# A change to a kernel

A Trainium2 kernel in Tile for eight cores. Each change is traced through the code before it is run; then its result is given, and at the end why.

## The reference

~~~python
import jax, jax.numpy as jnp
from jax import lax
import numpy as np
D_MODEL = 1024
BATCH = 1
SEQ = 512
DEPTH = 1
CHUNK = 64
CONV_W = D_MODEL
CONV_A_K = 3
LRU_W = D_MODEL
LRU_HEADS = 8
LRU_BW = LRU_W // LRU_HEADS
CONV_B_K = 4
LRU_C = 8.0
D_FF = 4 * D_MODEL
N_MOD = 6
N_IN = 3 * CONV_W + 2 * LRU_W + 2 * D_MODEL
EPS = 1e-6
SPLITS = (CONV_W, 2 * CONV_W, 3 * CONV_W, 3 * CONV_W + LRU_W,
          3 * CONV_W + 2 * LRU_W, 3 * CONV_W + 2 * LRU_W + D_MODEL)
kernel_name = "hybrid_shortconv_rglru_sandwich_adaln"
def rms_norm(x, g):
    xf = x.astype(jnp.float32)
    y = xf * lax.rsqrt(jnp.mean(xf * xf, axis=-1, keepdims=True) + EPS)
    return (y * g.astype(jnp.float32)).astype(x.dtype)
def causal_dwconv(x, w, b):
    k_w = w.shape[0]
    s = x.shape[1]
    xp = jnp.pad(x, ((0, 0), (k_w - 1, 0), (0, 0)))
    y = b
    for k in range(k_w):
        y = y + xp[:, k:k + s, :] * w[k]
    return y
def block_diag_linear(x, w, b):
    bsz, s, _ = x.shape
    xh = x.reshape(bsz, s, LRU_HEADS, LRU_BW)
    y = jnp.einsum("bshi,hij->bshj", xh, w).reshape(bsz, s, LRU_W)
    return y + b
def _lin_combine(left, right):
    a1, b1 = left
    a2, b2 = right
    return a1 * a2, a2 * b1 + b2
def chunked_linear_scan(a, b):
    bsz, s, w = a.shape
    n = s // CHUNK
    a_c = a.reshape(bsz, n, CHUNK, w)
    b_c = b.reshape(bsz, n, CHUNK, w)
    a_cum, h_loc = lax.associative_scan(_lin_combine, (a_c, b_c), axis=2)
    def step(h_prev, inp):
        a_k, h_k = inp
        h_full = h_k + a_k * h_prev[:, None, :]
        return h_full[:, -1, :], h_full
    h0 = jnp.zeros((bsz, w), a.dtype)
    _, hs = lax.scan(step, h0, (jnp.swapaxes(a_cum, 0, 1), jnp.swapaxes(h_loc, 0, 1)))
    return jnp.swapaxes(hs, 0, 1).reshape(bsz, s, w)
def rg_lru(x, w_r, b_r, w_i, b_i, lam):
    xf = x.astype(jnp.float32)
    r = jax.nn.sigmoid(block_diag_linear(xf, w_r.astype(jnp.float32), b_r.astype(jnp.float32)))
    i = jax.nn.sigmoid(block_diag_linear(xf, w_i.astype(jnp.float32), b_i.astype(jnp.float32)))
    log_a = -LRU_C * r * jax.nn.softplus(-lam.astype(jnp.float32))
    a = jnp.exp(log_a)
    mult = jnp.sqrt(-jnp.expm1(2.0 * log_a))
    h = chunked_linear_scan(a, mult * (i * xf))
    return h.astype(x.dtype)
def hybrid_mixer(h, w_in, conv_a_w, conv_a_b, w_a_out, conv_b_w, conv_b_b,
                 w_gate_r, b_gate_r, w_gate_i, b_gate_i, lru_lambda, w_b_out, w_o):
    proj = h @ w_in
    b_a, c_a, v_a, x_b, g_b, u_a, u_b = jnp.split(proj, SPLITS, axis=-1)
    y_a = b_a * causal_dwconv(c_a * v_a, conv_a_w, conv_a_b)
    x_b = causal_dwconv(x_b, conv_b_w, conv_b_b)
    y_b = rg_lru(x_b, w_gate_r, b_gate_r, w_gate_i, b_gate_i, lru_lambda) * jax.nn.gelu(g_b)
    m = jax.nn.sigmoid(u_a) * (y_a @ w_a_out) + jax.nn.sigmoid(u_b) * (y_b @ w_b_out)
    return m @ w_o
def sq_relu_mlp(h, w_up, w_down):
    return jnp.square(jax.nn.relu(h @ w_up)) @ w_down
def setup_float32(seed: int = 0) -> dict:
    key = jax.random.key(0)
    ks = jax.random.split(key, 24)
    L, D = DEPTH, D_MODEL
    f32 = jnp.float32
    def nrm(k, shape, scale):
        return jax.random.normal(k, shape, f32) * scale
    u = jax.random.uniform(ks[15], (L, LRU_W), f32, 0.9, 0.999)
    return {
        "x": nrm(ks[0], (BATCH, SEQ, D), 1.0),
        "c": nrm(ks[1], (BATCH, D), 1.0),
        "w_mod": nrm(ks[2], (L, D, N_MOD * D), 0.5 * D ** -0.5),
        "b_mod": nrm(ks[3], (L, N_MOD * D), 0.02),
        "g_pre_mix": 1.0 + nrm(ks[4], (L, D), 0.02),
        "g_post_mix": 1.0 + nrm(ks[5], (L, D), 0.02),
        "w_in": nrm(ks[6], (L, D, N_IN), D ** -0.5),
        "conv_a_w": nrm(ks[7], (L, CONV_A_K, CONV_W), CONV_A_K ** -0.5),
        "conv_a_b": nrm(ks[8], (L, CONV_W), 0.02),
        "w_a_out": nrm(ks[9], (L, CONV_W, D), CONV_W ** -0.5),
        "conv_b_w": nrm(ks[10], (L, CONV_B_K, LRU_W), CONV_B_K ** -0.5),
        "conv_b_b": nrm(ks[11], (L, LRU_W), 0.02),
        "w_gate_r": nrm(ks[12], (L, LRU_HEADS, LRU_BW, LRU_BW), LRU_BW ** -0.5),
        "b_gate_r": nrm(ks[13], (L, LRU_W), 0.02),
        "w_gate_i": nrm(ks[14], (L, LRU_HEADS, LRU_BW, LRU_BW), LRU_BW ** -0.5),
        "b_gate_i": nrm(ks[16], (L, LRU_W), 0.02),
        "lru_lambda": jnp.log(u) - jnp.log1p(-u),
        "w_b_out": nrm(ks[17], (L, LRU_W, D), LRU_W ** -0.5),
        "w_o": nrm(ks[18], (L, D, D), D ** -0.5),
        "g_pre_mlp": 1.0 + nrm(ks[19], (L, D), 0.02),
        "g_post_mlp": 1.0 + nrm(ks[20], (L, D), 0.02),
        "w_mlp_up": nrm(ks[21], (L, D, D_FF), D ** -0.5),
        "w_mlp_down": nrm(ks[22], (L, D_FF, D), D_FF ** -0.5),
    }
def reference_float32(x, c, w_mod, b_mod, g_pre_mix, g_post_mix, w_in, conv_a_w, conv_a_b,
              w_a_out, conv_b_w, conv_b_b, w_gate_r, b_gate_r, w_gate_i, b_gate_i,
              lru_lambda, w_b_out, w_o, g_pre_mlp, g_post_mlp, w_mlp_up, w_mlp_down):
    c_act = jax.nn.silu(c)
    for l in range(DEPTH):
        mod = (c_act @ w_mod[l] + b_mod[l])[:, None, :]
        sh_m, sc_m, gt_m, sh_f, sc_f, gt_f = jnp.split(mod, N_MOD, axis=-1)
        h = rms_norm(x, g_pre_mix[l]) * (1.0 + sc_m) + sh_m
        y = hybrid_mixer(h, w_in[l], conv_a_w[l], conv_a_b[l], w_a_out[l],
                         conv_b_w[l], conv_b_b[l], w_gate_r[l], b_gate_r[l],
                         w_gate_i[l], b_gate_i[l], lru_lambda[l], w_b_out[l], w_o[l])
        x = x + gt_m * rms_norm(y, g_post_mix[l])
        h = rms_norm(x, g_pre_mlp[l]) * (1.0 + sc_f) + sh_f
        y = sq_relu_mlp(h, w_mlp_up[l], w_mlp_down[l])
        x = x + gt_f * rms_norm(y, g_post_mlp[l])
    return x
_drawn_inputs = setup_float32
def setup_float32(seed=0):
    import zlib
    import numpy as np
    out = dict(_drawn_inputs(seed))
    spreads = {}
    factors = {'g_pre_mix': 5.911,
     'g_post_mix': 8.0,
     'conv_a_b': 64.0,
     'conv_b_b': 64.0,
     'b_gate_r': 200.0,
     'b_gate_i': 200.0,
     'g_pre_mlp': 28.139,
     'g_post_mlp': 104.964}
    for name, (base, spread) in spreads.items():
        noise = np.random.default_rng([zlib.crc32(name.encode()), seed]).standard_normal(out[name].shape)
        drawn = base * np.exp(spread * noise) if base else spread * noise
        out[name] = __import__('jax').numpy.asarray(drawn.astype(out[name].dtype))
    for name, factor in factors.items():
        out[name] = (out[name] * factor).astype(out[name].dtype)
    return out
def setup_inputs():
    return {k: jnp.asarray(v).astype(jnp.bfloat16) for k, v in setup_float32(0).items()}
def reference(**inputs):
    out = reference_float32(**{k: v.astype(jnp.float32) for k, v in inputs.items()})
    return jax.tree.map(lambda v: v.astype(jnp.bfloat16), out)
~~~

## The kernel

This version passes the check below.

~~~python
from concourse import mybir
import concourse.bass as bass
from concourse.masks import make_identity
AX = ("core_a", "core_b", "hbm")
ACT = mybir.ActivationFunctionType
ALU = mybir.AluOpType
GROUPS = [list(range(8))]
def input_shard_spec():
    last2 = (None, AX)
    return {
        "c": (None, AX),
        "w_mod": (None, AX, None),
        "conv_a_w": (None, None, AX),
        "conv_a_b": last2,
        "conv_b_w": (None, None, AX),
        "conv_b_b": last2,
        "w_gate_r": (None, AX, None, None),
        "b_gate_r": last2,
        "w_gate_i": (None, AX, None, None),
        "b_gate_i": last2,
        "lru_lambda": last2,
        "w_a_out": (None, None, AX),
        "w_b_out": (None, None, AX),
        "w_mlp_up": (None, None, AX),
        "w_mlp_down": (None, AX, None),
    }
def kernel(tc, ins, outs):
    nc = tc.nc
    bf = mybir.dt.bfloat16
    f32 = mybir.dt.float32
    P = 128
    D = 1024
    S = 512
    K = 8
    T = 64
    EPS = 1e-6
    with tc.sbuf_pool(name="sb", bufs=1) as sb, tc.psum_pool(name="ps", bufs=8) as ps:
        def st(shape, dt, name, tag=None):
            return sb.tile(shape, dt, name=name, tag=tag or name)
        def bank(name, shape=None, dt=f32):
            return ps.tile(shape or [P, S], dt, name=name, tag="bank")
        held = {
            "modA": ("ya0", "ya1", "yb0", "yb1", "modB", "m0", "m1", "modC", "h20", "h21"),
            "m1": ("modD",),
            "h21": ("dn00", "dn01", "dn1a0", "dn1a1", "dn1b0", "dn1b1", "out0", "out1a", "out1b"),
        }
        def exchange(name, dst, src, sems=1, behind=None, **kw):
            with tc.collective(replica_groups=GROUPS, shared_outs=[dst], sems=sems, stream=name) as cc:
                r = cc.sems[0]
                inc = cc.remote_dma_broadcast_einops(dst, src, remote_sem=r, **kw)
                trigger = [one for one in nc.cur_bb.bb.instructions if "Trigger" in type(one).__name__][-1]
                cc.wait_inc(r, inc, acquire=[dst])
            if behind is not None:
                tc.add_manual_dep(trigger, behind.name,
                                  mybir.DependencyInfo(mybir.DependencyClass.NoSync, mybir.DependencyReason.SCHED_ONLY),
                                  reason="the later chunk's partial sums first")
            for other in held.pop(name, ()):
                tc.hold_ready_signals(GROUPS, trigger, stream=other)
            return trigger
        def after(load, producer):
            tc.add_manual_dep(load.ins, producer.ins.name,
                              mybir.DependencyInfo(mybir.DependencyClass.Sync, mybir.DependencyReason.DATA),
                              reason="load paced behind an exchange")
        with tc.manual_schedule(engines={mybir.EngineType.PE}):
            def order(later, earlier, reason):
                tc.add_manual_dep(later.ins, earlier.ins.name,
                                  mybir.DependencyInfo(mybir.DependencyClass.NoSync, mybir.DependencyReason.SCHED_ONLY),
                                  reason=reason)
            table = {"load": None, "since": []}
            def act_tables(name):
                load = nc.scalar.preload_act_table_set(name)
                for one in table["since"]:
                    order(load, one, "table set still in use")
                table["load"], table["since"] = load, []
            def act(*args, **kw):
                one = nc.scalar.activation(*args, **kw)
                order(one, table["load"], "table set")
                table["since"].append(one)
                return one
            last_load = [None]
            def load(out, in_, gate=None):
                one = nc.sync.dma_start(out=out, in_=in_)
                if last_load[0] is not None:
                    order(one, last_load[0], "load order")
                last_load[0] = one
                if gate is not None:
                    after(one, gate)
                return one
            LNEXP, GELUTANH = "natural_log_exp_and_others", "gelu_apprx_tanh_and_others"
            xt = st([P, 4, D], bf, "xt", "gath")
            def load_x(i):
                load(xt[:, i, :], ins["x"][0][i * P:(i + 1) * P, :])
            act_tables(LNEXP)
            load_x(0)
            cT = st([P, 1], bf, "cT")
            with tc.high_priority():
                nc.gpsimd.dma_start(out=cT[:], in_=ins["c"][0].rearrange("(p j) -> p j", j=1))
            wma = st([P, 2048], bf, "wma")
            load(wma[:], ins["w_mod"][0][:, 0:2048])
            for i in range(1, 4):
                load_x(i)
            pid = nc.sync.partition_id()
            ident = st([P, P], bf, "ident")
            with tc.high_priority():
                make_identity(nc, ident[:])
            w_in = ins["w_in"][0].rearrange("(k p) (s c) -> p k s c", p=P, s=7)
            seg_w = {}
            def load_seg(s, gate=None):
                w = st([P, K, P], bf, f"win{s}")
                seg_w[s] = w
                return load(w[:], w_in[:, :, s, bass.ds(pid * P, P)], gate)
            BA, CA, VA, XB, GB, UA, UB = range(7)
            load_seg(XB)
            class Rows:
                def __init__(self, name, items, gate=None):
                    self.tile = st([P, P], bf, name)
                    self.pos = {}
                    self.name = name
                    pos = 0
                    nc.vector.memset(self.tile[:], 0.0)
                    for item, n, eng in items:
                        src = ins[item][0]
                        src = src if len(src.shape) == 2 else src.rearrange("(t q) -> t q", q=P)
                        row = (load if eng is nc.sync else eng.dma_start)(self.tile[pos:pos + n, :], src)
                        if gate is not None:
                            after(row, gate)
                        self.pos[item] = pos
                        pos += n
                def columns(self):
                    pv = bank(self.name + "_ps", [P, P], bf)
                    nc.tensor.transpose(pv[:], self.tile[:], ident[:])
                    self.cols = st([P, P], f32, self.name + "_cols")
                    self.copied = nc.vector.tensor_copy(self.cols[:], pv[:])
                def __call__(self, item, i=0, n=1):
                    o = self.pos[item] + i
                    return self.cols[:, o:o + n]
            ra = Rows("ra", [("b_mod", 48, nc.scalar), ("g_pre_mix", 8, nc.scalar)])
            ones = st([P, P], bf, "ones")
            nc.vector.memset(ones[:], 1.0)
            epst = st([P, 1], f32, "epst")
            nc.vector.memset(epst[:], EPS)
            tiny = st([P, 1], f32, "tiny")
            nc.vector.memset(tiny[:], 1e-18)
            xb = st([P, S + 3], bf, "xb")
            nc.vector.memset(xb[:, 0:3], 0.0)
            cva = st([P, S + 2], bf, "cva")
            nc.vector.memset(cva[:, 0:2], 0.0)
            filler = st([P, S], bf, "filler")
            nc.vector.memset(filler[:], 0.5)
            C = T // 2
            count = {"0": C, "1a": C // 2, "1b": C // 2}
            spread = {one: st([P, 4 * (8 * n + 1)], bf, f"spread{one}") for one, n in count.items()}
            def spots(one, lo, hi):
                n = 8 * count[one]
                w = spread[one][:].rearrange("p (q z) -> p q z", z=n + 1)[:, lo:hi, 0:n]
                return w.rearrange("p q (a t w) -> p q a t w", a=2, w=4)[:, :, :, :, 0]
            ce = st([P, 1], f32, "ce")
            act(ce[:], cT[:], ACT.Exp, scale=-1.0)
            cd = st([P, 1], f32, "cd")
            nc.vector.tensor_scalar_add(cd[:], ce[:], 1.0)
            nc.vector.reciprocal(cd[:], cd[:])
            cact = st([P, 1], bf, "cact")
            nc.vector.tensor_mul(cact[:], cd[:], cT[:])
            mod = st([P, 48], f32, "mod")
            def mod_part(w, n, name):
                pm = bank(name + "_ps", [P, n])
                for t in range(n):
                    nc.tensor.matmul(pm[:, t:t + 1], w[:, t * P:(t + 1) * P], cact[:], start=True, stop=True)
                mine = st([P, n], f32, name + "_mine")
                sent = nc.vector.tensor_copy(mine[:], pm[:])
                got = st([P, 8, n], f32, name + "_got")
                trigger = exchange(name, got[:], mine[:], sems=16 if name == "modA" else 1, repeat="R p f -> S p R f")
                return got, sent, trigger
            def mod_sum(got, lo, n):
                first = nc.vector.tensor_reduce(mod[:, lo:lo + n], got[:].rearrange("p r f -> p f r"), axis=mybir.AxisListType.X, op=ALU.add)
                nc.vector.tensor_add(mod[:, lo:lo + n], mod[:, lo:lo + n], ra("b_mod", lo, n))
                return first
            scratch = bank("scratch")
            def warm(n):
                for _ in range(n):
                    nc.tensor.matmul(scratch[:], filler[:, 0:P], filler[:], start=True, stop=True)
            xn = st([P, 4, D], bf, "xn")
            ssx = st([P, 4, 2], f32, "ssx")
            rsx = st([P, 4], f32, "rsx")
            junk = st([P, D], bf, "junk")
            junk2 = st([P, D], bf, "junk2")
            pxT = [bank(f"pxT{j}", [P, 2, S], bf) for j in range(4)]
            done = {}
            def x_tile(i):
                F = 512
                ttr = nc.vector.tensor_tensor_reduce(out=junk2[:, F:], in0=xt[:, i, F:], in1=xt[:, i, F:], scale=1.0 / D, scalar=EPS, op0=ALU.mult,
                                               op1=ALU.add, accum_out=ssx[:, i, 1:2])
                if i == 1:
                    order(ttr, modA_sent, "modulation first")
                    order(ttr, ra.copied, "modulation first")
                sq = act(junk[:, 0:F], xt[:, i, 0:F], ACT.Square, accum_out=ssx[:, i, 0:1])
                if i >= 2:
                    order(sq, done[i - 1][0], "one tile after another")
                if i == 2:
                    order(sq, done[i - 1][1], "one tile after another")
                if i == 3:
                    order(ttr, done[1][2], "one tile after another")
                ln = act(rsx[:, i:i + 1], ssx[:, i, 0:1], ACT.Ln, bias=ssx[:, i, 1:2], scale=1.0 / D)
                ex = act(rsx[:, i:i + 1], rsx[:, i:i + 1], ACT.Exp, scale=-0.5)
                norm = nc.vector.tensor_scalar(xn[:, i, :], xt[:, i, :], rsx[:, i:i + 1], None, op0=ALU.mult)
                done[i] = (ln, ex, norm)
                for k in range(K):
                    nc.tensor.transpose(pxT[k // 2][:, k % 2, i * P:(i + 1) * P], xn[:, i, k * P:(k + 1) * P], ident[:])
                return norm
            ra.columns()
            rb = Rows("rb", [("conv_b_w", 4, nc.sync), ("conv_b_b", 1, nc.sync), ("lru_lambda", 1, nc.sync),
                             ("b_gate_r", 1, nc.sync), ("b_gate_i", 1, nc.sync)])
            with tc.high_priority():
                gotA, modA_sent, _ = mod_part(wma, 16, "modA")
            wgr = st([P, P], bf, "wgr")
            wgi = st([P, P], bf, "wgi")
            load_seg(GB, modA_sent)
            load(wgr[:], ins["w_gate_r"][0, 0])
            load(wgi[:], ins["w_gate_i"][0, 0])
            va_load = load_seg(CA)
            for s in (VA, BA, UA, UB):
                load_seg(s)
            xs = st([T, D], bf, "xs")
            for h in range(2):
                load(xs[h * C:(h + 1) * C, :], ins["x"][0][bass.ds(pid * C + h * 256, C), :])
            wao = st([P, K, P], bf, "wao")
            load(wao[:], ins["w_a_out"][0].rearrange("(p k) c -> p k c", k=K))
            wbo = st([P, K, P], bf, "wbo")
            load(wbo[:], ins["w_b_out"][0].rearrange("(p k) c -> p k c", k=K))
            wo = st([P, K, D], bf, "wo")
            wup = st([P, K, 512], bf, "wup")
            wo_src = ins["w_o"][0].rearrange("(k p) c -> p k c", p=P)
            def load_wo(lo, hi, gate=None):
                load(wo[:, lo:hi], wo_src[:, lo:hi], gate)
            wmod_part = {}
            def load_mod(name, lo, n, gate=None):
                w = st([P, n * P], bf, name)
                load(w[:], ins["w_mod"][0][:, lo * P:(lo + n) * P], gate)
                wmod_part[name] = w
            load_mod("wmB", 16, 8)
            load_wo(0, 2)
            x_tile(0)
            rc = Rows("rc", [("conv_a_w", 3, nc.gpsimd), ("conv_a_b", 1, nc.gpsimd), ("g_post_mix", 8, nc.gpsimd),
                             ("g_pre_mlp", 8, nc.gpsimd), ("g_post_mlp", 8, nc.gpsimd)], modA_sent)
            warm(5)
            for one in spread.values():
                nc.gpsimd.memset(one[:], 0.0)
            x_tile(1)
            vx = x_tile(2)
            after(va_load, vx)
            with tc.high_priority():
                mod_sum(gotA, 0, 16)
                g1 = st([P, K], f32, "g1")
                g1_done = nc.vector.scalar_tensor_tensor(g1[:], mod[:, 8:16], 1.0, ra("g_pre_mix", 0, 8), op0=ALU.add, op1=ALU.mult)
            hT = st([P, K, S], bf, "hT")
            def make_h():
                for k in range(K):
                    src = pxT[k // 2][:, k % 2, :]
                    if k in (2, 3, 6):
                        act(hT[:, k, :], src, ACT.Identity, bias=mod[:, k:k + 1], scale=g1[:, k:k + 1])
                    else:
                        nc.vector.tensor_scalar(hT[:, k, :], src, g1[:, k:k + 1], mod[:, k:k + 1], op0=ALU.mult, op1=ALU.add)
            x_tile(3)
            rb.columns()
            order(rb.copied, g1_done, "input first")
            make_h()
            KS = (0, 2, 1, 3, 4, 5, 6, 7)
            def proj(s, p=None, ks=KS):
                p = p or bank(f"proj{s}")
                for k in ks:
                    nc.tensor.matmul(p[:], seg_w[s][:, k, :], hT[:, k, :], start=k == KS[0], stop=k == KS[-1])
                return p
            pxb = proj(XB)
            nc.vector.tensor_copy(xb[:, 3:], pxb[:])
            diag_b = st([P, 4, P], bf, "diag_b")
            for t in range(4):
                dg = nc.vector.tensor_scalar_mul(diag_b[:, t, :], ident[:], rb("conv_b_w", t))
            lab = st([P, 1], f32, "lab")
            act(lab[:], rb("lru_lambda"), ACT.Abs)
            act(lab[:], lab[:], ACT.Exp, scale=-1.0)
            act(lab[:], lab[:], ACT.Ln, bias=1.0)
            lmx = st([P, 1], f32, "lmx")
            nc.gpsimd.tensor_scalar(lmx[:], rb("lru_lambda"), -1.0, 0.0, op0=ALU.mult, op1=ALU.max)
            csn = st([P, 1], f32, "csn")
            nc.gpsimd.tensor_add(csn[:], lab[:], lmx[:])
            nc.gpsimd.tensor_scalar_mul(csn[:], csn[:], -2.0)
            bgh = st([P, 2], f32, "bgh")
            nc.gpsimd.tensor_scalar_mul(bgh[:], rb("b_gate_r", 0, 2), 0.5)
            act_tables(GELUTANH)
            pgb = proj(GB, ks=KS[0:3])
            pcb = bank("pcb")
            for t in range(4):
                nc.tensor.matmul(pcb[:], diag_b[:, t, :], xb[:, t:t + S], start=t == 0, stop=t == 3)
            xc = st([P, S], bf, "xc")
            act(xc[:], pcb[:], ACT.Identity, bias=rb("conv_b_b"))
            proj(GB, pgb, KS[3:5])
            pgr = bank("pgr")
            nc.tensor.matmul(pgr[:], wgr[:], xc[:], start=True, stop=True)
            pgi = bank("pgi")
            nc.tensor.matmul(pgi[:], wgi[:], xc[:], start=True, stop=True)
            proj(GB, pgb, KS[5:8])
            tr = st([P, S], f32, "tr")
            act(tr[:], pgr[:], ACT.Tanh, bias=bgh[:, 0:1], scale=0.5)
            tn = st([P, S], f32, "tn")
            act(tn[:], tr[:], ACT.Tanh, bias=csn[:], scale=csn[:])
            ti = st([P, S], bf, "ti")
            act(ti[:], pgi[:], ACT.Tanh, bias=bgh[:, 1:2], scale=0.5)
            gg = st([P, S], bf, "gg")
            act(gg[:], pgb[:], ACT.Gelu_apprx_tanh)
            act_tables(LNEXP)
            ix = st([P, S], bf, "ix")
            ix_done = nc.vector.scalar_tensor_tensor(ix[:], ti[:], 1.0, xc[:], op0=ALU.add, op1=ALU.mult)
            a = st([P, S], f32, "a")
            csn2 = st([P, 1], f32, "csn2")
            nc.gpsimd.tensor_scalar_mul(csn2[:], csn[:], 2.0)
            H = S // 2
            HALF = [slice(h * H, (h + 1) * H) for h in range(2)]
            lm = st([P, S], f32, "lm")
            mul = st([P, S], bf, "mul")
            for c in HALF:
                one = act(a[:, c], tr[:, c], ACT.Exp, scale=csn2[:], bias=csn2[:])
                if c.start:
                    order(one, mul_done, "halves in turn")
                act(lm[:, c], tn[:, c], ACT.Ln, scale=-0.25, bias=tiny[:])
                mul_done = act(mul[:, c], lm[:, c], ACT.Exp, scale=0.5)
            act_tables(GELUTANH)
            bb = st([P, S], bf, "bb")
            hs = st([P, S], f32, "hs")
            yb = st([P, S], bf, "yb")
            def branch_b(h):
                c = HALF[h]
                one = nc.vector.scalar_tensor_tensor(bb[:, c], a[:, c], 1.0, ix[:, c], op0=ALU.add, op1=ALU.mult)
                if h:
                    order(one, cva_done, "halves in turn")
                nc.vector.tensor_mul(bb[:, c], mul[:, c], bb[:, c])
                nc.vector.tensor_tensor_scan(hs[:, c], a[:, c], bb[:, c], 0.0 if h == 0 else hs[:, H - 1:H], op0=ALU.mult, op1=ALU.add)
                done = nc.vector.tensor_mul(yb[:, c], hs[:, c], gg[:, c])
                return done
            ya = st([P, S], bf, "ya")
            def share(name, y, h, behind=None):
                t = st([P, K, H], bf, f"{name}_all{h}")
                exchange(f"{name}{h}", t[:], y[:, HALF[h]], behind=behind, repeat="R (q k) f -> S (R q) k f", sizes={"k": K})
                return t
            pca = proj(CA)
            ca = st([P, S], bf, "ca")
            order(nc.vector.tensor_copy(ca[:], pca[:]), ix_done, "scan first")
            rc.columns()
            diag = st([P, 3, P], bf, "diag")
            for t in range(3):
                nc.gpsimd.tensor_scalar_mul(diag[:, t, :], ident[:], rc("conv_a_w", t))
            pva = proj(VA)
            yb0_done = branch_b(0)
            yb_all = [share("yb", yb, 0)]
            cva_done = nc.vector.tensor_mul(cva[:, 2:], pva[:], ca[:])
            order(cva_done, yb0_done, "scan first")
            pba = proj(BA)
            ba = st([P, S], bf, "ba")
            for c in HALF:
                act(ba[:, c], pba[:, c], ACT.Copy)
            ya_all = []
            for h, c in enumerate(HALF):
                pcv = bank(f"pcv{h}", [P, H])
                for t in range(3):
                    nc.tensor.matmul(pcv[:], diag[:, t, :], cva[:, c.start + t:c.stop + t], start=t == 0, stop=t == 2)
                ya_done = nc.vector.scalar_tensor_tensor(ya[:, c], pcv[:], rc("conv_a_b"), ba[:, c], op0=ALU.add, op1=ALU.mult)
                if h == 0:
                    ya0_done = ya_done
                    ya_all.append(share("ya", ya, 0))
                    order(branch_b(1), ya0_done, "halves in turn")
            def proj_half(s, h):
                p = bank(f"proj{s}{h}", [P, H])
                for k in range(K):
                    nc.tensor.matmul(p[:], seg_w[s][:, k, :], hT[:, k, HALF[h]], start=k == 0, stop=k == K - 1)
                return p
            def mix_b(h, su):
                pb = bank(f"pb{h}", [P, H])
                for k in range(K):
                    nc.tensor.matmul(pb[:], wbo[:, k, :], yb_all[h][:, k, :], start=k == 0, stop=k == K - 1)
                mb = st([P, H], bf, f"mb{h}")
                nc.vector.tensor_mul(mb[:], pb[:], su[:])
                return mb
            def mix_a_mm(h, pa, ks):
                for k in ks:
                    nc.tensor.matmul(pa[:], wao[:, k, :], ya_all[h][:, k, :], start=k == 0, stop=k == K - 1)
            def mix_a(h, pa, su, mb):
                ma = st([P, H], bf, f"ma{h}")
                nc.vector.tensor_mul(ma[:], pa[:], su[:])
                mm = st([P, 8, C], bf, f"mm{h}")
                done = nc.vector.tensor_add(mm[:].rearrange("p s t -> p (s t)"), ma[:], mb[:])
                t = st([P, 8, C], bf, f"m_in{h}")
                sent = exchange(f"m{h}", t[:], mm[:], rearrange="R p S t -> S p R t")
                return t, done, sent
            def over_k(a):
                return a.unsqueeze(1).to_broadcast([P, K, C])
            def over_t(a):
                return a.unsqueeze(2).to_broadcast([P, K, C])
            m_in = [None, None]
            load_wo(2, 4)
            load_wo(4, 5)
            load_wo(5, 6, ya0_done)
            load_mod("wmC", 24, 16)
            load_wo(6, 8)
            gated = [None]
            def gate(s, h):
                pu = proj_half(s, h)
                tu = st([P, H], bf, f"tu{s}{h}")
                act(tu[:], pu[:], ACT.Tanh, scale=0.5)
                su = st([P, H], bf, f"su{s}{h}")
                gated[0] = nc.vector.tensor_scalar(su[:], tu[:], 0.5, 0.5, op0=ALU.mult, op1=ALU.add)
                return su
            sua0 = gate(UA, 0)
            sub0 = gate(UB, 0)
            pxo = bank("pxo", [P, K, T], bf)
            for k in range(K):
                nc.tensor.transpose(pxo[:, k, :], xs[:, k * P:(k + 1) * P], ident[0:T, 0:T])
            xT = st([P, 2, K, C], bf, "xT")
            nc.vector.tensor_copy(xT[:].rearrange("p h k t -> p k h t"), pxo[:].rearrange("p k (h t) -> p k h t", h=2))
            gotB, modB_sent, _ = mod_part(wmod_part["wmB"], 8, "modB")
            mb0 = mix_b(0, sub0)
            pa0 = bank("pa0", [P, H])
            mix_a_mm(0, pa0, range(K))
            m_in[0], m0_done, _ = mix_a(0, pa0, sua0, mb0)
            sua1 = gate(UA, 1)
            gotC, modC_sent, modC_trigger = mod_part(wmod_part["wmC"], 16, "modC")
            order(modC_sent, m0_done, "mixer first")
            ya_all.append(share("ya", ya, 1, modC_trigger))
            yb_all.append(share("yb", yb, 1, modC_trigger))
            def load_up(i, gate=None):
                load(wup[:, 2 * i:2 * i + 2], ins["w_mlp_up"][0].rearrange("(k p) c -> p k c", p=P)[:, 2 * i:2 * i + 2], gate)
            sub1 = gate(UB, 1)
            load_up(0, gated[0])
            for i in range(1, 4):
                load_up(i)
            act_tables(LNEXP)
            order(mod_sum(gotB, 16, 8), m0_done, "mixer first")
            ggm = st([P, K], f32, "ggm")
            nc.vector.tensor_mul(ggm[:], mod[:, 16:24], rc("g_post_mix", 0, 8))
            ggm_b = st([P, K, C], bf, "ggm_b")
            nc.vector.tensor_copy(ggm_b[:], over_t(ggm[:]))
            def out_proj(py, h, ks):
                for k in ks:
                    for d in range(K):
                        nc.tensor.matmul(py[:, d, :], wo[:, k, d * P:(d + 1) * P], m_in[h][:, k, :], start=k == 0 and d == 0, stop=k == K - 1 and d == K - 1)
            def sum_sq(sq, name):
                pss = bank(name + "_ss", [P, C])
                for k in range(K):
                    nc.tensor.matmul(pss[:], ones[:], sq[:, k, :], start=k == 0, stop=k == K - 1)
                return pss
            def rstd(pss, name):
                ln = st([P, C], f32, name + "_ln")
                act(ln[:], pss[:], ACT.Ln, bias=epst[:], scale=1.0 / D)
                rs = st([P, C], bf, name + "_rs")
                act(rs[:], ln[:], ACT.Exp, scale=-0.5)
                return rs
            def norm_a(h, py):
                sq2 = st([P, K, C], bf, f"sq2{h}")
                act(sq2[:], py[:], ACT.Square)
                yg = st([P, K, C], bf, f"yg{h}")
                nc.vector.tensor_mul(yg[:], py[:], ggm_b[:])
                return sq2, yg
            def norm_b(h, pss, yg):
                rs2 = rstd(pss, f"n2{h}")
                t2 = st([P, K, C], bf, f"t2{h}")
                nc.vector.tensor_mul(t2[:], yg[:], over_k(rs2[:]))
                x1 = st([P, K, C], bf, f"x1{h}")
                nc.vector.tensor_add(x1[:], t2[:], xT[:, h])
                sq3 = st([P, K, C], bf, f"sq3{h}")
                act(sq3[:], x1[:], ACT.Square)
                return x1, sq3
            def norm_c(h, pss, x1):
                xg = st([P, K, C], bf, f"xg{h}")
                nc.vector.tensor_mul(xg[:], x1[:], g2_b[:])
                rs3 = rstd(pss, f"n3{h}")
                t3 = st([P, K, C], bf, f"t3{h}")
                nc.vector.tensor_mul(t3[:], xg[:], over_k(rs3[:]))
                h2 = st([P, K, C], bf, f"h2{h}")
                done = nc.vector.tensor_add(h2[:], t3[:], sh_b[:])
                t = st([P, 8, K, C], bf, f"h2_all{h}")
                exchange(f"h2{h}", t[:], h2[:], repeat="R p k t -> S p R k t")
                return t, done
            py = [bank(f"py{h}", [P, K, C]) for h in range(2)]
            out_proj(py[0], 0, range(8))
            with tc.high_priority():
                sq2_0, yg_0 = norm_a(0, py[0])
            ss2_0 = sum_sq(sq2_0, "n20")
            with tc.high_priority():
                x1_0, sq3_0 = norm_b(0, ss2_0, yg_0)
            mod_sum(gotC, 24, 16)
            g2 = st([P, K], f32, "g2")
            nc.vector.scalar_tensor_tensor(g2[:], mod[:, 32:40], 1.0, rc("g_pre_mlp", 0, 8), op0=ALU.add, op1=ALU.mult)
            g2_b = st([P, K, C], bf, "g2_b")
            nc.vector.tensor_copy(g2_b[:], over_t(g2[:]))
            sh_b = st([P, K, C], bf, "sh_b")
            nc.vector.tensor_copy(sh_b[:], over_t(mod[:, 24:32]))
            ss3_0 = sum_sq(sq3_0, "n30")
            with tc.high_priority():
                h2_0, h2_done = norm_c(0, ss3_0, x1_0)
            pa1 = bank("pa1", [P, H])
            mb1 = mix_b(1, sub1)
            mix_a_mm(1, pa1, range(K))
            m_in[1], m1_done, _ = mix_a(1, pa1, sua1, mb1)
            h2_all = [h2_0]
            load_mod("wmD", 40, 8, m1_done)
            wdn = st([P, 4, D], bf, "wdn", "gath")
            for i in range(2):
                load(wdn[:, 2 * i:2 * i + 2], ins["w_mlp_down"][0].rearrange("(k p) c -> p k c", p=P)[:, 2 * i:2 * i + 2])
            N = 8 * C
            hid = [st([P, 4, N], bf, f"hid{c}") for c in range(2)]
            def up(c, f):
                p = bank(f"pup{c}{f}", [P, N])
                for k in range(K):
                    nc.tensor.matmul(p[:], wup[:, k, f * P:(f + 1) * P], h2_all[c][:, :, k, :], start=k == 0, stop=k == K - 1)
                r = st([P, N], f32, f"rl{f}")
                act(r[:], p[:], ACT.Relu)
                nc.vector.tensor_mul(hid[c][:, f, :], r[:], p[:])
            def tokens(t, one):
                if one == "0":
                    return t
                n = count[one]
                lo = n if one == "1b" else 0
                return t.rearrange("p (s t) -> p s t", t=C)[:, :, lo:lo + n]
            part, parts, sq4, x1t = {}, {}, {}, {}
            for one, n in count.items():
                part[one] = [st([P, 8, 4, n], bf, f"part{one}{j}") for j in range(2)]
                parts[one] = [st([P, 8, 4, n], bf, f"parts{one}{j}") for j in range(2)]
                sq4[one] = st([P, K, n, 4], bf, f"sq4{one}")
            def down(one, d, size, eng, p=None, fs=range(4)):
                n = count[one]
                c = int(one[0])
                p = p or bank(f"pdn{one}{d}", [P, size, 8 * n])
                for e in range(size):
                    for f in fs:
                        nc.tensor.matmul(p[:, e, :], wdn[:, f, (d + e) * P:(d + e + 1) * P], tokens(hid[c][:, f, :], one), start=e == 0 and f == 0, stop=e == size - 1 and f == 3)
                if fs[-1] < 3:
                    return p
                src = p[:].rearrange("p e (s t) -> p s e t", t=n)
                dst = part[one][d // 4][:, :, d % 4:d % 4 + size, :]
                if eng is nc.vector:
                    return nc.vector.tensor_copy(dst, src)
                return act(dst, src, ACT.Copy)
            def send(one, j):
                return exchange(f"dn{one}{j}", parts[one][j][:], part[one][j][:], rearrange="R p S k t -> S p R k t")
            def tail_reduce(one, j):
                n = count[one]
                py2 = bank(f"py2{one}{j}", [P, 4, n])
                for r in range(8):
                    nc.tensor.matmul(py2[:].rearrange("p k t -> p (k t)"), ident[:], parts[one][j][:, r].rearrange("p k t -> p (k t)"), start=r == 0, stop=r == 7)
                act(sq4[one][:, 4 * j:4 * j + 4], py2[:].unsqueeze(3).to_broadcast([P, 4, n, 4]), ACT.Square)
                scale = ggf[:, 4 * j:4 * j + 4].rearrange("p (q a) -> p q a", a=2).unsqueeze(3).to_broadcast([P, 2, 2, n])
                nc.vector.tensor_mul(spots(one, 2 * j, 2 * j + 2), py2[:].rearrange("p (q a) t -> p q a t", a=2), scale)
            def turn_x1(c, x1):
                p = bank(f"x1t_ps{c}", [P, 2, P])
                nc.gpsimd.tensor_copy(spots("0", 0, 4), x1[:].rearrange("p (q a) t -> p q a t", a=2))
                for k in range(K):
                    nc.tensor.matmul(p[:, k % 2, :], spread["0"][:, k * P:(k + 1) * P], ident[:], start=k == 0, stop=k == K - 1)
                x1t[c] = st([P, 256], bf, f"x1t{c}")
                nc.vector.tensor_copy(x1t[c][:], p[:].rearrange("p a b -> p (a b)"))
            def rows(one):
                m = 4 * count[one]
                lo = m if one == "1b" else 0
                return slice(lo, lo + m)
            def tail_out(one):
                m = 4 * count[one]
                r = rows(one)
                pss = bank(f"ss4{one}", [P, 1])
                for k in range(K):
                    nc.tensor.matmul(pss[r], sq4[one][:, k].rearrange("p t w -> p (t w)"), ones[:, 0:1], start=k == 0, stop=k == K - 1, tile_position=(0, r.start))
                po = bank(f"po{one}", [P, 2, P])
                for k in range(K):
                    nc.tensor.matmul(po[r, k % 2, :], spread[one][:, k * m:(k + 1) * m], ident[:], start=k == 0, stop=k == K - 1, tile_position=(0, r.start))
                ln = st([P, 1], f32, f"ln4{one}")
                act(ln[r], pss[r], ACT.Ln, bias=epst[r], scale=1.0 / D)
                rs = st([P, 1], f32, f"rs4{one}")
                act(rs[r], ln[r], ACT.Exp, scale=-0.5)
                of = st([P, 256], bf, f"of{one}")
                done = nc.vector.scalar_tensor_tensor(of[r], po[r].rearrange("p a b -> p (a b)"), rs[r], x1t[int(one[0])][r], op0=ALU.mult, op1=ALU.add)
                return of, done
            def store(one, o_all):
                n = count[one]
                ov = outs[0][0].rearrange("(c r h t) (q e) -> c h (t q) r e", c=2, h=C // n, t=n, q=4)
                return nc.sync.dma_start(out=ov[int(one[0]), int(one == "1b")], in_=o_all[rows(one)])
            def tail_send(one, of, behind=None):
                o_all = st([P, 8, 256], bf, f"o_all{one}")
                r = rows(one)
                trigger = exchange(f"out{one}", o_all[r], of[r], behind=behind, repeat="R p f -> S p R f")
                return trigger, o_all
            V, A = nc.vector, nc.scalar
            turn_x1(0, x1_0)
            warm(2)
            up(0, 0)
            up(0, 1)
            out_proj(py[1], 1, range(8))
            sq2_1, yg_1 = norm_a(1, py[1])
            up(0, 2)
            ss2_1 = sum_sq(sq2_1, "n21")
            x1_1, sq3_1 = norm_b(1, ss2_1, yg_1)
            up(0, 3)
            p0 = down("0", 0, 2, A, None, range(3))
            ss3_1 = sum_sq(sq3_1, "n31")
            h2_all.append(norm_c(1, ss3_1, x1_1)[0])
            p2 = down("0", 2, 2, V, None, range(3))
            down("0", 0, 2, A, p0, range(3, 4))
            down("0", 2, 2, V, p2, range(3, 4))
            send("0", 0)
            down("0", 4, 2, A)
            down("0", 6, 2, V)
            send("0", 1)
            gotD, _, _ = mod_part(wmod_part["wmD"], 8, "modD")
            mod_sum(gotD, 40, 8)
            ggf = st([P, K], f32, "ggf")
            nc.vector.tensor_mul(ggf[:], mod[:, 40:48], rc("g_post_mlp", 0, 8))
            turn_x1(1, x1_1)
            up(1, 0)
            up(1, 1)
            tail_reduce("0", 0)
            up(1, 2)
            tail_reduce("0", 1)
            up(1, 3)
            of0, _ = tail_out("0")
            _, o0 = tail_send("0", of0)
            down("1a", 0, 4, A)
            send("1a", 0)
            down("1a", 4, 4, V)
            send("1a", 1)
            down("1b", 0, 4, A)
            send("1b", 0)
            tail_reduce("1a", 0)
            down("1b", 4, 2, V)
            last = down("1b", 6, 2, A)
            sent = send("1b", 1)
            after(store("0", o0), last)
            tail_reduce("1a", 1)
            of1, _ = tail_out("1a")
            _, o1 = tail_send("1a", of1, sent)
            tail_reduce("1b", 0)
            tail_reduce("1b", 1)
            of2, last = tail_out("1b")
            _, o2 = tail_send("1b", of2)
            after(store("1a", o1), last)
            store("1b", o2)
~~~

## The check

Each version is built for the chip and then run in the instruction-level simulator with its race detector on. The run must end, and the outputs must be finite and agree with the reference within bounds. A version can fail by a data race, a semaphore race, a deadlock, NaN or inf, wrong values, a read of memory that it has not written, or a refusal by the build. The simulator fills memory that was never written with NaN and refuses most reads of bytes that still belong to an earlier tile. Tile gives a tile its slot at its first write; tiles of one tag take their slots in the order in which the code first writes them, while other ready work may be reordered; a deadlock over slots is found when the kernel is built. The race detector takes semaphore waits and drains, with what follows from them, as order. Queue order serves between TensorE's matmuls and transposes, except in the row-tile case below; on another engine it does not order a compute instruction's write after an earlier compute instruction's read, whatever the distance. It also counts as data races, when nothing orders them, two engines on one PSUM bank and 32-partition quadrant, reads included; two matmuls from different row tiles of one tiling mode into one bank and quadrant; and two Pool instructions in which different Q7 cores both read or both write the same 16 partitions, the cores being counted from each operand's start partition. A wait on an engine's compute instruction covers its earlier compute instructions. Most reads of SBUF or PSUM bytes last written under another tensor's name are refused, padding included.

## Change 1, to the kernel above

~~~diff
--- before.py
+++ after.py
@@ -483,6 +483,8 @@
             with tc.high_priority():
                 sq2_0, yg_0 = norm_a(0, py[0])
             ss2_0 = sum_sq(sq2_0, "n20")
+            pa1 = bank("pa1", [P, H])
+            mix_a_mm(1, pa1, range(K))
             with tc.high_priority():
                 x1_0, sq3_0 = norm_b(0, ss2_0, yg_0)
             mod_sum(gotC, 24, 16)
@@ -495,9 +497,7 @@
             ss3_0 = sum_sq(sq3_0, "n30")
             with tc.high_priority():
                 h2_0, h2_done = norm_c(0, ss3_0, x1_0)
-            pa1 = bank("pa1", [P, H])
             mb1 = mix_b(1, sub1)
-            mix_a_mm(1, pa1, range(K))
             m_in[1], m1_done, _ = mix_a(1, pa1, sua1, mb1)
             h2_all = [h2_0]
             load_mod("wmD", 40, 8, m1_done)
@@ -506,10 +506,12 @@
                 load(wdn[:, 2 * i:2 * i + 2], ins["w_mlp_down"][0].rearrange("(k p) c -> p k c", p=P)[:, 2 * i:2 * i + 2])
             N = 8 * C
             hid = [st([P, 4, N], bf, f"hid{c}") for c in range(2)]
-            def up(c, f):
-                p = bank(f"pup{c}{f}", [P, N])
-                for k in range(K):
+            def up(c, f, p=None, ks=range(K)):
+                p = p or bank(f"pup{c}{f}", [P, N])
+                for k in ks:
                     nc.tensor.matmul(p[:], wup[:, k, f * P:(f + 1) * P], h2_all[c][:, :, k, :], start=k == 0, stop=k == K - 1)
+                if ks[-1] < K - 1:
+                    return p
                 r = st([P, N], f32, f"rl{f}")
                 act(r[:], p[:], ACT.Relu)
                 nc.vector.tensor_mul(hid[c][:, f, :], r[:], p[:])
@@ -542,9 +544,16 @@
                 return exchange(f"dn{one}{j}", parts[one][j][:], part[one][j][:], rearrange="R p S k t -> S p R k t")
             def tail_reduce(one, j):
                 n = count[one]
-                py2 = bank(f"py2{one}{j}", [P, 4, n])
-                for r in range(8):
-                    nc.tensor.matmul(py2[:].rearrange("p k t -> p (k t)"), ident[:], parts[one][j][:, r].rearrange("p k t -> p (k t)"), start=r == 0, stop=r == 7)
+                if one == "0":
+                    s4 = st([P, 4, 4, n], f32, "s4")
+                    nc.vector.tensor_add(s4[:], parts[one][j][:, 0:4], parts[one][j][:, 4:8])
+                    nc.vector.tensor_add(s4[:, 0:2], s4[:, 0:2], s4[:, 2:4])
+                    py2 = st([P, 4, n], f32, f"py2{j}")
+                    nc.vector.tensor_add(py2[:], s4[:, 0], s4[:, 1])
+                else:
+                    py2 = bank(f"py2{one}{j}", [P, 4, n])
+                    for r in range(8):
+                        nc.tensor.matmul(py2[:].rearrange("p k t -> p (k t)"), ident[:], parts[one][j][:, r].rearrange("p k t -> p (k t)"), start=r == 0, stop=r == 7)
                 act(sq4[one][:, 4 * j:4 * j + 4], py2[:].unsqueeze(3).to_broadcast([P, 4, n, 4]), ACT.Square)
                 scale = ggf[:, 4 * j:4 * j + 4].rearrange("p (q a) -> p q a", a=2).unsqueeze(3).to_broadcast([P, 2, 2, n])
                 nc.vector.tensor_mul(spots(one, 2 * j, 2 * j + 2), py2[:].rearrange("p (q a) t -> p q a t", a=2), scale)
@@ -588,34 +597,36 @@
             turn_x1(0, x1_0)
             warm(2)
             up(0, 0)
-            up(0, 1)
             out_proj(py[1], 1, range(8))
             sq2_1, yg_1 = norm_a(1, py[1])
-            up(0, 2)
+            half = up(0, 1, None, range(4))
             ss2_1 = sum_sq(sq2_1, "n21")
             x1_1, sq3_1 = norm_b(1, ss2_1, yg_1)
-            up(0, 3)
-            p0 = down("0", 0, 2, A, None, range(3))
+            up(0, 1, half, range(4, K))
+            up(0, 2)
+            half = up(0, 3, None, range(4))
             ss3_1 = sum_sq(sq3_1, "n31")
             h2_all.append(norm_c(1, ss3_1, x1_1)[0])
+            up(0, 3, half, range(4, K))
+            p0 = down("0", 0, 2, A, None, range(3))
             p2 = down("0", 2, 2, V, None, range(3))
             down("0", 0, 2, A, p0, range(3, 4))
             down("0", 2, 2, V, p2, range(3, 4))
             send("0", 0)
-            down("0", 4, 2, A)
-            down("0", 6, 2, V)
-            send("0", 1)
             gotD, _, _ = mod_part(wmod_part["wmD"], 8, "modD")
             mod_sum(gotD, 40, 8)
             ggf = st([P, K], f32, "ggf")
             nc.vector.tensor_mul(ggf[:], mod[:, 40:48], rc("g_post_mlp", 0, 8))
-            turn_x1(1, x1_1)
+            down("0", 4, 2, A)
+            down("0", 6, 2, V)
+            send("0", 1)
             up(1, 0)
             up(1, 1)
             tail_reduce("0", 0)
             up(1, 2)
             tail_reduce("0", 1)
             up(1, 3)
+            turn_x1(1, x1_1)
             of0, _ = tail_out("0")
             _, o0 = tail_send("0", of0)
             down("1a", 0, 4, A)
@@ -624,11 +635,11 @@
             send("1a", 1)
             down("1b", 0, 4, A)
             send("1b", 0)
-            tail_reduce("1a", 0)
             down("1b", 4, 2, V)
             last = down("1b", 6, 2, A)
             sent = send("1b", 1)
             after(store("0", o0), last)
+            tail_reduce("1a", 0)
             tail_reduce("1a", 1)
             of1, _ = tail_out("1a")
             _, o1 = tail_send("1a", of1, sent)
~~~

### Trace

1. The hunks in diff order.
 - `pa1 = bank("pa1", ...)` and `mix_a_mm(1, pa1, range(K))` move up to just behind `sum_sq(sq2_0, "n20")`: one PSUM bank of tag `bank`, reading `wao` and `ya_all[1]`.
 - `up` gains `p` and `ks`, so one bank can be filled in two visits.
 - `tail_reduce("0", j)` sums eight blocks on the Vector engine through new SBUF tiles `s4`, `py20`, `py21` instead of identity matmuls into a bank.
 - The `up(0, f)` order changes, with `up(0,1)` and `up(0,3)` split 4+4.
 - `mod_part(... "modD")`, `mod_sum` and `ggf` move ahead of `down("0", 4..7)` and `send("0", 1)`.
 - `turn_x1(1, x1_1)` moves from before `up(1, 0)` to after `up(1, 3)`; it touches `spread["0"]`, bank `x1t_ps1` and `x1t[1]`.
 - `tail_reduce("1a", 0)` moves behind `send("1b", 1)`.

2. Moved `mix_a_mm(1, ...)`. Can TensorE, whose order is the written one, stall for ever on `ya_all[1]`? The exchange `ya1` was issued earlier from `ya`, behind `modC_trigger`, and the modC matmuls precede `out_proj(py[0], ...)`. Nothing it needs comes from a later matmul. Banks live around it are `scratch` (kept until `warm(2)`), `py0`, `n20_ss`, `pa1`, `n30_ss`, then `pb1`: six of eight, and `py0` and `n20_ss` drain through Scalar and Vector work. No cycle arises.

3. The split `up`. First visit k=0..3: `start` is true at k=0 only, `stop` false, and `ks[-1]=3 < 7` returns `p` before the Relu. Second visit k=4..7: `start` false, `stop` true at 7, then Relu and multiply. Between the visits TensorE writes `n21_ss` or `n31_ss`. Could those clear the open group's bits? The Trainium skill's PSUM page says that `first_mm` clears bits over its own 2 KiB bank and the quadrants written. Here each tile is its own bank while live (`pup01` [P,256] f32 is 1 KiB, the pool pads to a bank), so the partial sums stay. Live at the worst point: `py1`, `pup00`, `pup01`, `n21_ss`, later `pup02`, `pup03`, `n31_ss`: at most seven, and most have drained. All four `hid[0][:, f]` are complete before `down("0", ..., range(3, 4))`; f=0..2 are complete before the first `range(3)`.

4. modD moved. Its ready signals are held behind the `m1` trigger, and `mix_a(1, ...)` has issued that exchange. `wmD` loads after `m1_done`. `ggf` is still written before `tail_reduce("0", 0)`. `send("0", 0)` still follows the `h21` exchange made by `norm_c(1, ...)`, so the streams held behind `h21` keep their order. This closes.

5. The new Vector reduction. `parts["0"][j]` is [P,8,4,32] bf16; r 0..3 plus 4..7 goes to `s4` [P,4,4,32] f32, then rows 0,1 += 2,3 in place at identical addresses, then `s4[:, 0] + s4[:, 1]` into `py2` [P,4,32]. All eight blocks are counted once, in f32. All operands are SBUF starting at partition 0, legal on Vector and then Scalar. The second `s4` takes the slot after the first's readers, by the pool's release. Every byte read was written under its own name.

6. Space. Does growth of 2048 + 512 + 512 = 3072 bytes fit? The total runs close, so by bytes per partition, padded to 32.
 - `gath` 8192, `wma` 4096, `win` 14336, `wo` 16384, `wup` 8192, `wao`/`wbo` 4096, `wmB..D` 8192, `xs` 2048, `wgr`/`wgi` 512: 66048.
 - `ident`, `ones`, Rows and columns 2816; `xb`, `cva`, `filler` 3136; `spread` 4192; `mod` and its pieces 1920; `xn`, the junks, `hT` 20480; `diag_b`, `diag` 1792: 34336.
 - Branch tiles `xc` to `ya` 18432; `ca`, `ba` 2048; four shares 16384; gates 4096; mixer pieces 4096; `xT` and three broadcasts 2560: 47616.
 - Norm tiles 8960, `h2_all` 8192, `hid` 4096, `rl` 4096, `part`/`parts` 16384, `sq4` 4096, `x1t` 1024, `of` 1536, `o_all` 12288: 60672.
 - About 23 small tiles of 32: 736.

 The sum is 209408; with 3072, 212480, against about 208 KiB. It fits by a few hundred bytes, though the exact limit is stated only approximately by the Trainium skill's SBUF page.

7. The moved `turn_x1(1, x1_1)`. Does anything still need `spread["0"]` when it runs? Its first instruction is `nc.gpsimd.tensor_copy(spots("0", 0, 4), ...)`, covering all four q blocks: q=0..3, a=0..1, t=0..31, w=0, i.e. 256 data columns. `tail_reduce("0", 0)` writes `spots("0", 0, 2)` and `tail_reduce("0", 1)` writes `spots("0", 2, 4)`: exactly the same columns, holding `py2 * ggf`. Their only reader is `tail_out("0")`, through `spread[one][:, k * m:(k + 1) * m]`, m=128.

8. Order before: `turn_x1(1)`, `tail_reduce("0",0)`, `tail_reduce("0",1)`, `tail_out("0")`; the copied x1 is consumed into `x1t[1]`, then overwritten. Order now: `tail_reduce("0",0)`, `tail_reduce("0",1)`, `turn_x1(1)`, `tail_out("0")`. Dependencies follow the written order, so the Pool copy waits for both Vector multiplies and replaces them. The matmuls for k=0..7 in `tail_out("0")` then all read `x1_1`. No race, since every pair touches one tracked tile; no unwritten bytes either.

9. Effect: `po0` holds the transposed `x1_1`, while `rs` still comes from `sq4["0"]`, which is right. `of0 = x1_1 * rs + x1t[0]` in place of `y * ggf * rs + x1t[0]`. The MLP term of the first 256 output rows is another half's residual without the `g_post_mlp` gain (factor 104.964). The values are finite and far off. `x1t[1]` itself is right, so chunks 1a and 1b are unaffected.

10. `tail_reduce("1a", 0)` later: own tiles `parts["1a"]`, `spread["1a"]`; read by `tail_out("1a")` afterwards. This closes.

11. Weighing: deadlock, banks and space close, space narrowly. The overwrite of `spread["0"]` is certain on every schedule that respects the dependencies, and shows only when outputs are compared. The forecast is wrong values in the first half of the output.

Verdict before the run: it gives wrong values (chance of passing: 3 in 100).

### Result

The version gave wrong values.

~~~text
AssertionError: relative error 7.031224e-01 > 2e-2
assert 0.7031224120925822 < 0.02
~~~

## Trying a fix

Steps 7 to 9 found it: the moved `turn_x1(1, x1_1)` overwrites the products in `spread["0"]` before `tail_out("0")`. Half the rows losing a dominant MLP term fits 0.703 against 0.02, near 1/√2. Moving the call behind `tail_out("0")` keeps it late and frees those columns.

~~~diff
--- before.py
+++ after.py
@@ -627,7 +627,7 @@
             tail_reduce("0", 1)
             up(1, 3)
-            turn_x1(1, x1_1)
             of0, _ = tail_out("0")
             _, o0 = tail_send("0", of0)
+            turn_x1(1, x1_1)
             down("1a", 0, 4, A)
             send("1a", 0)
~~~

The Pool copy now waits for the last `po0` matmul, so `tail_out("0")` reads its own products, and `x1t[1]` is still written before `tail_out("1a")`. No tile is added, and `x1t_ps1` drains through a Vector copy that needs no later matmul, so neither space nor banks should fail. `x1_1` merely lives longer. The remaining risk is a second numerical fault hidden behind the large error. Chance of passing: 93 in 100.

The patched version passed the check.

The pass confirms that the early overwrite was the fault in the simulator; the patched version was not run on a chip. The patch cures the fault, because `tail_out("0")` now reads its own products. In written TensorE order `down("1a", 0, 4, A)` stands behind the `x1t_ps1` matmuls, whose Pool copy now waits for the last `po0` matmul. The old place before `tail_reduce("0", 0)` would also keep the products intact.

## Why change 1 failed

The rule comes from the code: `turn_x1` and `tail_reduce("0", j)` share the columns that `spots("0", 0, 4)` selects in `spread["0"]`, and a later write in program order wins. Before the change, `turn_x1(1, x1_1)` stood before the first `tail_reduce("0", 0)`, so the x1 values were already consumed when the products arrived. By the code, a chip would compute the same wrong rows; the checker is not being strict.

The trace in hindsight. The forecast before the first run was right. Steps 7 and 8 decided it, and they hold: the copy stood between both `tail_reduce("0", j)` calls and `tail_out("0")`. Step 6 leaned on a limit that the skill gives approximately. That the run reached the comparison settles its space doubt and the deadlock questions of steps 2 to 4, for the simulator. The pass of the patched version shows no second fault in the values behind the first.

To carry over. When a call that uses a shared scratch tile is moved, list every other writer and reader of that tile and check that no live value sits in it at the new place; Tile's dependencies keep the written order, even when that order overwrites data still needed.
